# A change to a kernel

A Trainium2 kernel in Tile. Each change is traced through the code before it is run; then its result is given, and at the end why.

## The inputs

From the reference program:

~~~python
D_MODEL = 1024
BATCH = 1
SEQ = 512
DEPTH = 2
ATT_HEADS = 8
ATT_HEAD_DIM = 64
ATT_WIDTH = ATT_HEADS * ATT_HEAD_DIM
IDX_HEADS = 4
IDX_DIM = 64
TOPK_MAX = 256
Q_BLOCK = 128
M_HEADS = 4
M_HEAD_DIM = 128
M_WIDTH = M_HEADS * M_HEAD_DIM
CHUNK = 128
CONV_K = 4
D_FF = 2816
ROPE_THETA = 10000.0
EPS = 1e-6
IN_SIZES = (ATT_WIDTH, ATT_HEAD_DIM, ATT_HEAD_DIM, IDX_HEADS * IDX_DIM, IDX_DIM, IDX_HEADS, 2 * M_WIDTH, M_WIDTH, M_WIDTH, M_HEADS, M_HEADS)
IN_COLS = ATT_WIDTH + 2 * ATT_HEAD_DIM + IDX_HEADS * IDX_DIM + IDX_DIM + IDX_HEADS + 4 * M_WIDTH + 2 * M_HEADS
kernel_name = "hybrid_dsa_mlstm_macaron"
_drawn_inputs = setup_inputs
def setup_inputs(seed: int = 0) -> dict:
    key = jax.random.key(seed)
    keys = jax.random.split(key, 19)
    def nrm(k, shape, scale):
        return scale * jax.random.normal(k, shape, jnp.float32)
    mix_w = ATT_WIDTH + M_WIDTH
    return {
        "x": nrm(keys[0], (BATCH, SEQ, D_MODEL), 1.0),
        "ffn1_norm": 1.0 + nrm(keys[1], (DEPTH, D_MODEL), 0.02),
        "ffn1_w_gate": nrm(keys[2], (DEPTH, D_MODEL, D_FF), D_MODEL ** -0.5),
        "ffn1_w_up": nrm(keys[3], (DEPTH, D_MODEL, D_FF), D_MODEL ** -0.5),
        "ffn1_w_down": nrm(keys[4], (DEPTH, D_FF, D_MODEL), D_FF ** -0.5),
        "mix_norm": 1.0 + nrm(keys[5], (DEPTH, D_MODEL), 0.02),
        "w_in": nrm(keys[6], (DEPTH, D_MODEL, IN_COLS), D_MODEL ** -0.5),
        "conv_w": nrm(keys[7], (DEPTH, CONV_K, 1, 2 * M_WIDTH), CONV_K ** -0.5),
        "conv_b": nrm(keys[8], (DEPTH, 2 * M_WIDTH), 0.02),
        "gate_b": jnp.concatenate([nrm(keys[9], (DEPTH, M_HEADS), 0.1),
                                   3.0 + nrm(keys[10], (DEPTH, M_HEADS), 0.5)], axis=-1),
        "q_norm": 1.0 + nrm(keys[11], (DEPTH, ATT_HEAD_DIM), 0.02),
        "k_norm": 1.0 + nrm(keys[12], (DEPTH, ATT_HEAD_DIM), 0.02),
        "m_norm": 1.0 + nrm(keys[13], (DEPTH, M_HEADS, M_HEAD_DIM), 0.02),
        "w_out": nrm(keys[14], (DEPTH, mix_w, D_MODEL), mix_w ** -0.5),
        "ffn2_norm": 1.0 + nrm(keys[15], (DEPTH, D_MODEL), 0.02),
        "ffn2_w_gate": nrm(keys[16], (DEPTH, D_MODEL, D_FF), D_MODEL ** -0.5),
        "ffn2_w_up": nrm(keys[17], (DEPTH, D_MODEL, D_FF), D_MODEL ** -0.5),
        "ffn2_w_down": nrm(keys[18], (DEPTH, D_FF, D_MODEL), D_FF ** -0.5),
    }
def setup_inputs(seed=0):
    import zlib
    import numpy as np
    out = dict(_drawn_inputs(seed))
    spreads = {}
    factors = {'ffn1_norm': 3.039,
     'conv_b': 5.069,
     'q_norm': 8.0,
     'k_norm': 8.0,
     'm_norm': 4.462,
     'ffn2_norm': 4.321}
    for name, (base, spread) in spreads.items():
        noise = np.random.default_rng([zlib.crc32(name.encode()), seed]).standard_normal(out[name].shape)
        drawn = base * np.exp(spread * noise) if base else spread * noise
        out[name] = jnp.asarray(drawn.astype(out[name].dtype))
    for name, factor in factors.items():
        out[name] = (out[name] * factor).astype(out[name].dtype)
    return out
~~~

## The kernel

This version passes the check below. Parts that the changes do not touch are left out, as marked.

~~~python
import numpy as np
import concourse.bass as bass
import concourse.bacc as _bacc
import concourse.tile as tile
from concourse import bass_utils, mybir
F32 = mybir.dt.float32
F32R = mybir.dt.float32r
I32 = mybir.dt.int32
AF = mybir.ActivationFunctionType
ALU = mybir.AluOpType
AX = mybir.AxisListType
PSUM = bass.MemoryType.PSUM
P = 128
S = 512
D = 1024
DEPTH = 2
DFF = 2816
NKT = D // P
NB = S // P
FB = 256
NFB = DFF // FB
AH, AD = 8, 64
IH = 4
MH, MD = 4, 128
TOPK = 128
EPS = 1e-6
BIG = 1e30
FILL = -3.3e38
MARK = -3.4e38
UN = 1024
LAG = {"norm": 12, "prep": 3, "prep2": 4, "f0": 1, "q0": 12, "qprep": 5, "att": 2, "ml": 2, "hm": 9,
       "gates": 16, "ffn": 6, "ffn0": 8, "bc": 4, "g": 5, "fl": 1, "sc": 1, "attend": 3, "np": 1}
HEADS = (("o", 0), ("qk", 0), ("qk", 1), ("qk", 2), ("o", 1), ("qk", 3), ("o", 2), ("o", 3))
PLAIN = ((0, 0), (0, 1), (1, 0), (1, 1))
H = S // 2
WARM = 16
RAWS = 6
PRODUCTS = (("a11", "b11", 0, True), ("s2", "t2", 1, True), ("a12", "b21", 0, False), ("s1", "t1", 2, True),
            ("s3", "t3", 1, False), ("a22", "t4", 3, True), ("s4", "b22", 2, False))
DOWNS = {(1, 1): (), (5, 0): ((3, 0), (5, 1)), (5, 1): ((7, 2), (7, 3))}
START = (0, 4, 7)
POOLC = (0, 0)
PACE = {1: 2, 2: 1, 3: 1}
ORDER = (0, 1, 2, 3)
POOLU = tuple(range(4, 32))
GROUPS = [(0,)] + [(b, b + 1) for b in range(1, NFB, 2)]
BUFS = {"tmp": 4, "lg": 3, "pT": 2, "wi": 1, "wt": 1}
C_KI = 256
C_K = 320
C_W = 384
C_G = 388
C_V = 396
C_A = 460
class Trunk:
    def __init__(self, tc, t):
        self.tc = tc
        self.nc = tc.nc
        self.t = t
    def run(self):
        tc = self.tc
        with tc.tile_pool(name="const", bufs=1) as self.cp, \
             tc.tile_pool(name="wts", bufs=3) as self.wp, \
             tc.tile_pool(name="act", bufs=1) as self.ap_, \
             tc.tile_pool(name="tmp", bufs=4) as self.tp, \
             tc.tile_pool(name="sml", bufs=2) as self.sp, \
             tc.tile_pool(name="psm", bufs=4, space=PSUM) as self.pm, \
             tc.tile_pool(name="psa", bufs=3, space=PSUM) as self.pa:
            self.threads = []
            self.setup()
            with tc.manual_schedule(engines={mybir.EngineType.PE}):
                for l in range(DEPTH):
                    self.norm(self.g1[l], LAG["ffn"] if l else LAG["ffn0"])
                    self.ffn()
                    self.mixer(l)
                    self.norm(self.g2[l], LAG["ffn"])
                    self.ffn()
            for i in range(NKT):
                self.nc.sync.dma_start(self.t["out"][i], self.x[i])
    def spawn(self, gen, wait=0):
        self.threads.append([gen, wait])
    def tick(self):
        for th in list(self.threads):
            th[1] -= 1
            if th[1] <= 0:
                w = next(th[0], None)
                if w is None:
                    self.threads.remove(th)
                else:
                    th[1] = w
    def drain(self):
        while self.threads:
            self.tick()
    def join(self, flag):
        while not flag():
            self.tick()
    def setup(self):
        nc, cp, t = self.nc, self.cp, self.t
        self.x = []
        self.stream = []
        self.jobs = []
        self.last = []
        self.plan = self.ffn_plan()
        for l in range(DEPTH):
            self.ffn_units(l, "1")
            n0 = len(self.jobs)
            for u in range(4):
                self.add(t["w_a"][l, u], 2 * C_A)
# ... lines 108 to 110 left out
            for nm, h in HEADS:
                if nm == "o":
                    self.add(t["w_o"][l, h])
                else:
                    for i in range(2):
                        self.add(t["w_qk"][l, 2 * h + i])
            for u in range(8):
                self.add(t["w_out"][l, u])
            for i in POOLU:
                self.jobs[n0 + i] = self.jobs[n0 + i][:2] + (True,)
            self.ffn_units(l, "2")
        self.made = 0
# ... lines 123 to 126 left out
        for l in range(DEPTH):
            g = cp.tile([P, NKT], F32, name=f"g1_{l}", tag=f"g1_{l}")
            nc.scalar.dma_start(g, t["g1"][l])
            self.g1.append(g)
        for tag, shape, n in ([(f"y{c}{i}", [P, S], 1) for i in range(NKT) for c in "hl"] +
                              [("zah", [P, 4, S], 1), ("zal", [P, 4, S], 1), ("kT", [P, 4, S], 1),
                               ("qT", [P, AH, S], 1), ("s4a", [P, S], 4), ("s4b", [P, UN], 2)]):
            for _ in range(n):
                self.ap_.tile(shape, F32R, name=tag, tag=tag, bufs=n)
        warm = cp.tile([P, 1], F32, name="warm", tag="warm")
        nc.vector.memset(warm, 0.0)
        nc.scalar.activation(warm, warm, AF.Silu)
        self.ones = cp.tile([P, P], F32, name="ones", tag="ones")
        nc.gpsimd.memset(self.ones, 1.0)
        with self.tc.manual_schedule(engines={mybir.EngineType.PE}):
            ps = self.pa.tile([P, S], F32, name="aux", tag="aux")
            for _ in range(WARM):
                self.mm(ps[:, 0:P], self.ones, self.ones, True, True)
        with self.tc.high_priority(offset=20000):
            for i in range(NKT):
                xt = cp.tile([P, S], F32, name=f"x{i}", tag=f"x{i}")
                nc.sync.dma_start(xt, t["x"][i])
                self.x.append(xt)
                if i in START:
                    self.fetch()
        def const(nm, shape, src):
            c = cp.tile(shape, F32, name=nm, tag=nm)
            nc.sync.dma_start(c, src)
            return c
        self.zid = cp.tile([P, 3 * P], F32R, name="zid", tag="zid")
        z = self.tmp()[:, 0:3 * P]
        nc.sync.dma_start(z, t["ident"])
        nc.scalar.activation(self.zid, z, AF.Copy)
        z = self.zid.bitcast(F32)
        self.ident = z[:, P:2 * P]
        self.pick = cp.tile([32 + MH, MH], F32R, name="pick", tag="pick")
# ... lines 163 to 170 left out
    def ffn_plan(self):
        plan = [("U", 0, i) for i in range(4)]
        plan += [("U", 1, 0), ("U", 1, 1), ("D", 0, 0), ("D", 0, 1), ("U", 1, 2), ("U", 1, 3)]
        for gi in range(1, len(GROUPS)):
            for i, b in enumerate(GROUPS[gi]):
                if b == 1:
                    continue
                at = DOWNS.get((gi, i), ((3, 0), (5, 1)) if i == 0 else ((2, 2), (5, 3)))
                for p in range(7):
                    plan += [("D", gi - 1, u) for n, u in at if n == p]
                    plan.append(("Q", b, p))
                plan += [("D", gi - 1, u) for n, u in at if n == 7]
        return plan + [("D", len(GROUPS) - 1, u) for u in range(4)]
    def add(self, src, n=UN, dma=False):
        self.jobs.append((self.plain, (self.raw(src, n), n), dma))
    def raw(self, src, n=UN):
        self.stream.append((src, n))
        self.last.append(len(self.jobs))
        return len(self.stream) - 1
    def ffn_units(self, l, n):
        t = self.t
        for kind, b, i in self.plan:
            if kind == "U":
                m, u = PLAIN[i]
                self.add(t["w" + "gu"[m] + n][l, b, u], dma=b == 1 and (l > 0 or n == "2" or u == 1))
            elif kind == "D":
                self.add(t["wda" + n][l, i] if b == 0 else t["wdb" + n][l, b - 1, i], dma=b == 0)
            else:
                if i == 0:
                    q = {}
                form = PRODUCTS[i][0]
                new = {"a11": ("a11",), "s2": ("a21", "a22"), "a12": ("a12",)}.get(form, ())
                for nm in new:
                    q[nm] = self.raw(t["w" + "gu"[nm[1] == "2"] + n][l, b, int(nm[2]) - 1])
                for nm in {"s2": ("a11",), "s3": ("a11", "a21"), "a22": ("a22",), "s4": ("a12",)}.get(form, ()):
                    self.last[q[nm]] = len(self.jobs)
                self.jobs.append((self.form, (form, q), False))
    def fetch(self):
        src, n = self.stream[len(self.raws)]
        raw = self.wp.tile([P, UN], F32, name="raw", tag="raw", bufs=RAWS)
        self.nc.sync.dma_start(raw[:, :n], src)
        self.raws.append(raw)
    def got(self, i):
        while len(self.raws) <= i:
            self.fetch()
        return self.raws[i]
    def plain(self, i, n):
        return self.got(i)[:, :n]
    def form(self, nm, q):
        add, sub = ALU.add, ALU.subtract
        def comb(x, y, op, out=None):
            if out is None:
                out = self.ap_.tile([P, UN], F32, name="ws", tag="s4b", bufs=2)
            self.tc.keep_in_program_order(self.nc.gpsimd.tensor_tensor(out=out, in0=x, in1=y, op=op))
            return out
        if nm[0] == "a":
            return self.got(q[nm])
        if nm == "s2":
            q["s1"] = comb(self.got(q["a21"]), self.got(q["a22"]), add)
            q["s2"] = comb(q["s1"], self.got(q["a11"]), sub)
        elif nm == "s3":
            q["s3"] = comb(self.got(q["a11"]), self.got(q["a21"]), sub)
        elif nm == "s4":
            q["s4"] = comb(self.got(q["a12"]), q["s2"], sub, q["s2"])
        return q[nm]
    def unit(self, ahead=2):
        nc = self.nc
        while self.made < min(self.taken + 1 + ahead, len(self.jobs)):
            fn, args, pool = self.jobs[self.made]
            raw = fn(*args)
            n = raw.shape[-1]
            with self.tc.high_priority(offset=1000):
                hi = self.wp.tile([P, UN], F32R, name="whi", tag="whi")
                lo = self.wp.tile([P, UN], F32R, name="wlo", tag="wlo")
                nc.scalar.activation(hi[:, :n], raw, AF.Copy)
                if pool:
                    nc.scalar.activation(lo[:, :n], hi[:, :n].bitcast(F32), AF.Copy, scale=-1.0)
                    nc.gpsimd.dma_start(lo[:, :n], self.stream[args[0]][0], accum_op=ALU.add)
                else:
                    nc.vector.tensor_tensor(out=lo[:, :n], in0=raw, in1=hi[:, :n].bitcast(F32), op=ALU.subtract)
            self.made += 1
            self.loaded.append((hi, lo))
            while len(self.raws) < len(self.stream) and self.last[len(self.raws) - RAWS] < self.made:
                self.fetch()
        r = self.loaded[self.taken]
        self.loaded[self.taken] = None
        self.taken += 1
        return r
    def tmp(self, tag="tmp"):
        return self.tp.tile([P, S], F32, name=tag, tag=tag, bufs=BUFS[tag])
    def small(self, shape, nm):
        return self.sp.tile(shape, F32, name=nm, tag=nm)
    def mm(self, ps, lhsT, rhs, start, stop):
        self.nc.tensor.matmul(ps, lhsT, rhs, start=start, stop=stop)
    def mm3(self, ps, a, b, start, stop):
        self.mm(ps, a[0], b[0], start, False)
        self.mm(ps, a[0], b[1], False, False)
        self.mm(ps, a[1], b[0], False, stop)
    def rsqrt(self, ms, shape, out=None):
        nc = self.nc
        r = out if out is not None else self.small(shape, "rq_r")
        t = self.sp.tile(shape, I32, name="rq_t", tag="rq_t")
        e = self.small(shape, "rq_e")
        nc.vector.tensor_scalar(t, ms.bitcast(I32), 1, None, op0=ALU.logical_shift_right)
        nc.vector.tensor_scalar(r.bitcast(I32), t, -1, 0x5F3759DF, op0=ALU.mult, op1=ALU.add)
        for _ in range(3):
            nc.vector.scalar_tensor_tensor(e, r, -0.5, r, op0=ALU.mult, op1=ALU.mult)
            nc.vector.tensor_tensor(out=e, in0=e, in1=ms, op=ALU.mult)
            nc.vector.scalar_tensor_tensor(r, e, 1.5, r, op0=ALU.add, op1=ALU.mult)
        return r
    def norm(self, g, ffn=0):
# ... lines 282 to 284 left out
        if ffn:
            ya = [self.ap_.tile([P, 4, S], F32R, name=t, tag=t) for t in ("kT", "big")]
            yb = self.ap_.tile([P, 2, 4, S], F32R, name="qT", tag="qT")
        for i in range(NKT):
            if ffn:
                hi, lo = (ya[0][:, i, :], ya[1][:, i, :]) if i < 4 else (yb[:, 0, i - 4, :], yb[:, 1, i - 4, :])
            else:
                hi = self.ap_.tile([P, S], F32R, name=f"yh{i}", tag=f"yh{i}")
                lo = self.ap_.tile([P, S], F32R, name=f"yl{i}", tag=f"yl{i}")
# ... lines 294 to 302 left out
        self.rsb = self.ap_.tile([P, S], F32, name="rsb", tag="rsb")
# ... lines 304 to 306 left out
    def scale(self, acc):
        nc = self.nc
        ss = self.pa.tile([P, S], F32, name="aux", tag="aux")
# ... lines 310 to 318 left out
        bc = self.pa.tile([P, S], F32, name="aux", tag="aux")
        self.mm(bc, self.ones, dg, True, True)
        nc.scalar.activation(self.rsb, bc, AF.Copy)
        self.normed = True
        if self.gain is not None:
            self.rest = self.combine()
            next(self.rest)
    def combine(self):
        nc = self.nc
        self.yt = {}
        ys = [self.ap_.tile([P, 2, S], F32, name="ys", tag=t, bufs=n)
              for t, n in (("so", 2), ("so", 2), ("stk", 1), ("sc", 1))]
        def part(kh, sh):
            return [ys[2 * kh + p][:, :, sh * H:(sh + 1) * H] for p in range(2)]
        def scale(kh):
            for k in range(4 * kh, 4 * kh + 4):
                nc.vector.scalar_tensor_tensor(ys[k // 2][:, k % 2, :], self.x[k], self.gain[:, k:k + 1], self.rsb,
                                               op0=ALU.mult, op1=ALU.mult)
        def piece(pool, tag, bufs):
            return pool.tile([P, 2, H], F32, name="yc", tag=tag, bufs=bufs)
        def comb(out, x, y, eng):
            for p in range(2):
                eng.tensor_tensor(out=out[p], in0=x[p], in1=y[p], op=ALU.subtract)
        def op(tag, bufs=None):
            return self.ap_.tile([P, 2, H], F32R, name=tag, tag=tag, bufs=bufs)
        def split(nm, src, homes):
            self.yt[nm] = []
            for p in range(2):
                hi, lo = homes[2 * p:2 * p + 2]
                nc.scalar.activation(hi, src[p], AF.Copy)
                nc.vector.tensor_tensor(out=lo, in0=src[p], in1=hi.bitcast(F32), op=ALU.subtract)
                self.yt[nm].append((hi, lo))
        b11, b12, b21, b22 = [part(i, j) for i in range(2) for j in range(2)]
        t1 = [piece(self.tp, t, BUFS[t]) for t in ("wi", "wt")]
        t2 = [piece(self.ap_, "cv", 2) for _ in range(2)]
        scale(0)
        split("b11", b11, [op(t) for t in ("yh0", "yl0", "yh1", "yl1")])
        scale(1)
        comb(t1, b12, b11, nc.vector)
        comb(t2, b22, t1, nc.vector)
        split("t2", t2, [op(t) for t in ("yh2", "yl2", "yh3", "yl3")])
        split("b21", b21, [op(t) for t in ("yh4", "yl4", "yh5", "yl5")])
        comb(b12, b22, b12, nc.vector)
        comb(t2, t2, b21, nc.vector)
        split("t1", t1, [op(t) for t in ("yh6", "yl6", "yh7", "yl7")])
        yield
        split("t3", b12, [op("s4a", 4) for _ in range(4)])
        late = self.ap_.tile([P, 8, 2, H], F32R, name="qT", tag="qT")
        split("t4", t2, [late[:, i] for i in range(4)])
        split("b22", b22, [late[:, i] for i in range(4, 8)])
        yield
    def ffn(self):
        h = {}
        quad = None
        for kind, b, i in self.plan:
            gi = b if kind == "D" else (b + 1) // 2
            if kind != "D" and gi not in h:
                nf = 2 * len(GROUPS[gi])
                tags = ("zah", "zal") if gi % 2 else ("kT", "big")
                h[gi] = None
            if kind == "U":
                if i == 0:
                    ps = [[self.pm.tile([P, S], F32, name="mm", tag="mm") for _ in range(2)] for _ in range(2)]
                self.up_plain(ps, i)
                if i == 3:
                    if b == 0:
                        h[gi] = [self.ap_.tile([P, 2, S], F32R, name="h0", tag="s4b", bufs=2) for _ in range(2)]
                        with self.tc.high_priority(offset=500):
                            self.gate_plain(ps, h[gi])
                    else:
                        h[gi] = [self.ap_.tile([P, nf, S], F32R, name=t, tag=t) for t in tags]
                        next(self.rest)
                        with self.tc.high_priority(offset=500):
                            self.gate_plain(ps, h[gi])
            elif kind == "D":
                self.ffn_down(h[gi], 2 * len(GROUPS[gi]), i)
            else:
                if i == 0:
                    if h[gi] is None:
                        h[gi] = [self.ap_.tile([P, nf, S], F32R, name=t, tag=t) for t in tags]
                    quad = {}
                self.quad(quad, i, h[gi], 2 * (b - GROUPS[gi][0]))
    def up_plain(self, ps, i):
        m, u = PLAIN[i]
        hi, lo = self.unit()
        for k in range(4):
            for f in range(2):
                c = k * FB + f * P
                self.mm3(ps[m][f], (hi[:, c:c + P], lo[:, c:c + P]), self.y[u * 4 + k],
                         u == 0 and k == 0, u == 1 and k == 3)
            self.tick()
    def gate_plain(self, ps, h):
        nc = self.nc
        self.join(lambda: self.normed)
        gs = [self.tmp("lg") for _ in range(2)]
        for f in range(2):
            nc.vector.tensor_tensor(out=gs[f], in0=ps[0][f], in1=self.rsb, op=ALU.mult)
        for f in range(2):
            g = gs[f]
            nc.scalar.activation(g, g, AF.Silu)
            nc.vector.tensor_tensor(out=g, in0=g, in1=self.rsb, op=ALU.mult)
            t = self.tmp("pT")
            nc.vector.tensor_tensor(out=t, in0=ps[1][f], in1=g, op=ALU.mult)
            hi = h[0][:, f, :]
            nc.scalar.activation(hi, t, AF.Copy)
            nc.vector.tensor_tensor(out=h[1][:, f, :], in0=t, in1=hi.bitcast(F32), op=ALU.subtract)
    def quad(self, q, i, h, j):
        nc = self.nc
        nm, tn, bank, first = PRODUCTS[i]
        hi, lo = self.unit()
        if first:
            q[bank] = self.pm.tile([P, 2, H], F32, name="mm", tag="mm")
        ps = q[bank]
        for f in range(2):
            for k in range(4):
                c = slice(k * FB + f * P, k * FB + (f + 1) * P)
                y = self.yt[tn][k // 2]
                y = (y[0][:, k % 2, :], y[1][:, k % 2, :])
                for n, (a, r) in enumerate(((hi, y[0]), (hi, y[1]), (lo, y[0]))):
                    nc.tensor.matmul(ps[:, f, :], a[:, c], r, start=first and f == 0 and k == 0 and n == 0,
                                     stop=k == 3 and n == 2, skip_group_check=True)
            self.tick()
        def tile(tag):
            return self.tmp(tag).rearrange("p (f s) -> p f s", f=2)
        def put(g, u, sh):
            c = slice(sh * H, (sh + 1) * H)
            nc.vector.tensor_tensor(out=u, in0=u, in1=g, op=ALU.mult)
            nc.scalar.activation(h[0][:, j:j + 2, c], u, AF.Copy)
            nc.vector.tensor_tensor(out=h[1][:, j:j + 2, c], in0=u, in1=h[0][:, j:j + 2, c].bitcast(F32),
                                    op=ALU.subtract)
        with self.tc.high_priority(offset=300):
            self.assemble(q, nm, ps, tile, put)
    def assemble(self, q, nm, ps, tile, put):
        nc = self.nc
        if nm == "a11":
            q["q"] = tile("pT")
            nc.scalar.activation(q["q"], ps, AF.Copy)
        elif nm == "s2":
            q["u2"] = tile("lg")
            nc.vector.tensor_tensor(out=q["u2"], in0=ps, in1=q["q"], op=ALU.add)
        elif nm == "a12":
            q["g0"] = tile("pT")
            nc.scalar.activation(q["g0"], ps, AF.Silu)
        elif nm == "s3":
            q["u3"] = tile("lg")
            nc.vector.tensor_tensor(out=q["u3"], in0=ps, in1=q["q"], op=ALU.add)
            q["c22"] = tile("lg")
            nc.vector.tensor_tensor(out=q["c22"], in0=q[2], in1=q["u3"], op=ALU.add)
        elif nm == "a22":
            c21 = tile("tmp")
            nc.vector.tensor_tensor(out=c21, in0=q["u3"], in1=ps, op=ALU.subtract)
            put(q["g0"], c21, 0)
        elif nm == "s4":
            c12 = tile("tmp")
            nc.vector.tensor_tensor(out=c12, in0=ps, in1=q["u2"], op=ALU.add)
            nc.scalar.activation(c12, c12, AF.Silu)
            put(c12, q["c22"], 1)
    def ffn_down(self, h, nf, u):
        nc = self.nc
        w = UN // nf
        hi, lo = self.unit()
        for j in range(w // P):
            d = u * (w // P) + j
            ps = self.pa.tile([P, S], F32, name="aux", tag="aux")
            for f in range(nf):
                c = slice(f * w + j * P, f * w + (j + 1) * P)
                self.mm3(ps, (hi[:, c], lo[:, c]), (h[0][:, f, :], h[1][:, f, :]), f == 0, f == nf - 1)
                if f % 2:
                    self.tick()
            with self.tc.high_priority(offset=500):
                nc.vector.scalar_tensor_tensor(self.x[d], ps, 0.5, self.x[d], op0=ALU.mult, op1=ALU.add)
    def mixer(self, l):
        self.norm(self.gm[l])
        self.flips = 0
        self.fronted = False
        self.chosen = {0}
        self.conv = {}
# ... lines 496 to 504 left out
        self.join(lambda: self.fronted)
        self.so = {}
        for nm, h in HEADS:
            if nm == "o":
                self.proj_o(h)
            else:
                self.proj_qk(l, h, 0)
                self.proj_qk(l, h, 1)
# ... lines 513 to 517 left out
    def proj_tok(self, n):
        ps = [self.pm.tile([P, S], F32, name="mm", tag="mm") for _ in range(NB)]
        for u in range(4):
            hi, lo = self.unit()
            for b in range(NB):
                c = slice(b * P, (b + 1) * P)
                for k in range(2):
                    y = self.y[u * 2 + k]
                    w = slice(k * n, (k + 1) * n)
                    self.mm3(ps[b][:, :n], (y[0][:, c], y[1][:, c]), (hi[:, w], lo[:, w]),
                             u == 0 and k == 0, u == 3 and k == 1)
                self.tick()
        return ps
    def tables(self, row, c0, nm):
        nc = self.nc
        g = row[:, c0:c0 + AD].unsqueeze(1).to_broadcast([P, NB, AD])
        if nm == "ktab":
            t = self.tmp("wt").rearrange("p (b d) -> p b d", b=NB)
        else:
            t = self.ap_.tile([P, NB, 2 * AD], F32, name=nm, tag="hn")
# ... lines 538 to 547 left out
        return t
    def rotate(self, out, x, tab, n, tmp, eng):
        nc = self.nc
        def bc(a, m):
            return a.unsqueeze(1).to_broadcast([P, n, m])
        nc.vector.tensor_tensor(out=tmp, in0=x, in1=bc(tab[:, 0:AD], AD), op=ALU.mult)
        eng.tensor_tensor(out=out[:, :, 0:32], in0=x[:, :, 32:64], in1=bc(tab[:, AD:AD + 32], 32), op=ALU.mult)
        eng.tensor_tensor(out=out[:, :, 32:64], in0=x[:, :, 0:32], in1=bc(tab[:, AD + 32:2 * AD], 32),
                                op=ALU.mult)
        nc.vector.tensor_tensor(out=out, in0=out, in1=tmp, op=ALU.add)
    def proj_a(self, l):
        nc = self.nc
        row = self.ap_.tile([P, 136], F32, name="row", tag="row")
# ... lines 561 to 563 left out
        ps = self.proj_tok(C_A)
        a = self.ap_.tile([P, NB, C_V], F32, name="pa", tag="big")
        self.v = self.ap_.tile([P, NB, AD], F32, name="v", tag="v")
# ... lines 567 to 576 left out
        self.w = self.ap_.tile([P, NB, IH], F32, name="widx", tag="widx")
        nc.vector.tensor_scalar(self.w, a[:, :, C_W:C_W + IH], IH ** -0.5 * AD ** -0.5, None, op0=ALU.mult)
        self.gp = self.ap_.tile([P, NB, 2 * MH], F32, name="gp", tag="gp")
        nc.vector.tensor_tensor(out=self.gp, in0=a[:, :, C_G:C_G + 8],
                                in1=row[:, 128:136].unsqueeze(1).to_broadcast([P, NB, 8]), op=ALU.add)
        self.qiT = self.ap_.tile([P, IH, S], F32R, name="qiT", tag="zah")
        self.kT = self.ap_.tile([P, 4, S], F32R, name="kT", tag="kT")
        self.spawn(self.front(a, rk, ktab))
        self.spawn(self.gates(), LAG["gates"])
    def front(self, a, rk, ktab):
        nc = self.nc
        sts = []
        def prep(b):
# ... lines 590 to 599 left out
            pair = self.ap_.tile([P, 2, 4, P], F32R, name="stk", tag="so", bufs=2)
# ... lines 601 to 610 left out
        scs = self.ap_.tile([P, 9 * P], F32, name="sc", tag="sc")
# ... lines 612 to 632 left out
        self.spawn(self.select())
    def stack(self, src, st):
        nc = self.nc
        nc.scalar.activation(st[:, :, 0:AD], src, AF.Copy)
        nc.vector.tensor_tensor(out=st[:, :, AD:P], in0=src, in1=st[:, :, 0:AD].bitcast(F32), op=ALU.subtract)
        return st
    def flip(self, st, dst, g, b):
        nc = self.nc
        pt = self.pa.tile([P, 4, P], F32, name="aux", tag="aux")
        for j in range(0, 4, 2):
            self.mm(pt[:, j:j + 2, :], st[:, j, :], self.zid[:, P:3 * P], True, False)
            self.mm(pt[:, j:j + 2, :], st[:, j + 1, :], self.zid[:, 0:2 * P], False, True)
        with self.tc.high_priority(offset=2000):
            nc.scalar.activation(dst[:, g:g + 4, b * P:(b + 1) * P], pt, AF.Copy)
    def gates(self):
# ... lines 648 to 663 left out
        ps = self.pa.tile([P, S], F32, name="aux", tag="aux")
# ... lines 665 to 667 left out
        b = self.ap_.tile(n, F32, name="g_b", tag="g_b")
# ... lines 669 to 671 left out
        self.u = self.ap_.tile(n, F32, name="g_u", tag="g_u")
        nc.vector.tensor_tensor(out=self.u, in0=gp[:, :, 0:MH], in1=b, op=ALU.subtract)
        yield LAG["g"]
        pu = self.pa.tile([P, S], F32, name="aux", tag="aux")
        for c in range(NB):
            nc.tensor.transpose(pu[0:MH, c * P:(c + 1) * P], self.u[:, c, :], self.ident)
        with self.tc.high_priority(offset=2000):
# ... lines 679 to 690 left out
        self.mhl = self.ap_.tile([32 + MH, S], F32R, name="g_m", tag="g_m")
# ... lines 692 to 695 left out
        pt = self.pa.tile([P, S], F32, name="aux", tag="aux")
# ... lines 697 to 702 left out
        self.em = self.ap_.tile(n, F32, name="g_em", tag="g_em")
        nc.scalar.activation(self.em, mt, AF.Exp, scale=-1.0)
        self.mpb = self.ap_.tile([P, MH, NB], F32, name="g_mpb", tag="g_mpb")
        nc.vector.tensor_copy(self.mpb, pt[:, 16:32].rearrange("p (h c) -> p h c", c=NB))
    def proj_q(self, l):
        nc = self.nc
        ps = self.proj_tok(512)
        self.qT = self.ap_.tile([P, AH, S], F32R, name="qT", tag="qT")
        qa = []
        for b in range(NB):
            qa.append(self.ap_.tile([P, S], F32, name="qa", tag="s4a", bufs=4))
            nc.scalar.activation(qa[b], ps[b], AF.Copy, scale=self.rs[:, b:b + 1])
        self.spawn(self.qprep(qa))
    def qprep(self, qa):
        nc = self.nc
        ms = self.sp.tile([P, NB, AH], F32, name="qms", tag="qms", bufs=1)
# ... lines 719 to 724 left out
        rqs = self.rsqrt(ms, [P, NB, AH], out=self.sp.tile([P, NB, AH], F32, name="qrs", tag="qrs", bufs=1))
        for b in range(NB):
# ... lines 727 to 733 left out
            pair = self.ap_.tile([P, 2, 4, P], F32R, name="stk", tag="stk")
# ... lines 735 to 742 left out
    def score(self, qb, h, sc):
# ... lines 744 to 746 left out
        ps = self.pa.tile([P, S], F32, name="aux", tag="aux")
# ... lines 748 to 771 left out
    def attention(self):
        nc = self.nc
        zh = self.ap_.tile([P, 4, S], F32R, name="zah", tag="zah")
        zl = self.ap_.tile([P, 4, S], F32R, name="zal", tag="zal")
        self.zatt = (zh, zl)
        live = []
        heads = [(qb, h) for qb in ORDER for h in range(AH)]
        at = None
        step = 0
        while heads or live or at:
            if at:
                qb, a = at
                at = None
                tt = self.pa.tile([P, 4, P], F32, name="aux", tag="aux")
# ... lines 786 to 791 left out
            if live and live[0]["at"] + 1 + LAG["att"] <= step and "pT" in live[0]:
                it = live.pop(0)
                qb, h, nk = it["qb"], it["h"], it["qb"] + 1
                if h == 0:
                    op = self.pa.tile([P, S], F32, name="op", tag="op", bufs=1)
# ... lines 797 to 807 left out
            for it in live:
                if "pT" not in it and it["at"] + LAG["att"] <= step:
                    nk = it["qb"] + 1
                    n = nk * P
                    pt = self.pa.tile([P, S], F32, name="aux", tag="aux")
# ... lines 813 to 818 left out
            if heads and heads[0][0] in self.chosen and heads[0][0] < self.flips:
# ... lines 820 to 824 left out
                ps = self.pa.tile([P, S], F32, name="aux", tag="aux")
# ... lines 826 to 836 left out
    def proj_v(self):
        nc = self.nc
        ps = self.proj_tok(512)
        self.va = self.ap_.tile([P, NB, MH, MD + 1], F32, name="va", tag="big")
        nc.gpsimd.memset(self.va[:, :, :, MD:MD + 1], 1.0)
        for b in range(NB):
            nc.scalar.activation(self.va[:, b, :, 0:MD], ps[b].rearrange("p (h d) -> p h d", d=MD), AF.Copy,
                                 scale=self.rs[:, b:b + 1])
    def proj_chan(self):
        hi, lo = self.unit()
        ps = self.pm.tile([P, S], F32, name="mm", tag="mm")
        for k in range(NKT):
            c = slice(k * P, (k + 1) * P)
            self.mm3(ps, (hi[:, c], lo[:, c]), self.y[k], k == 0, k == NKT - 1)
            if k % 2:
                self.tick()
        return ps
    def proj_o(self, h):
        nc = self.nc
        ps = self.proj_chan()
        if h % 2 == 0:
            self.so2 = self.ap_.tile([P, 2, S], F32, name="so", tag="so", bufs=2)
        so = self.so2[:, h % 2, :]
        nc.vector.tensor_tensor(out=so, in0=ps, in1=self.rsb, op=ALU.mult)
        nc.scalar.activation(so, so, AF.Tanh, scale=0.5)
        self.so[h] = so
    def proj_qk(self, l, h, i):
        nc = self.nc
        ps = self.proj_chan()
        raw = self.ap_.tile([P, S + 4], F32, name="cv", tag="cv", bufs=2)
        nc.gpsimd.memset(raw[:, 0:3], 0.0)
        with self.tc.high_priority(offset=1500):
            nc.vector.tensor_tensor(out=raw[:, 3:3 + S], in0=ps, in1=self.rsb, op=ALU.mult)
            w = self.cw[l][:, i * MH + h, :]
            if i == 0:
                self.qk = self.ap_.tile([P, 2, S], F32, name="qk", tag="s4b", bufs=2)
# ... lines 873 to 887 left out
    def mlstm(self, l, h):
# ... lines 889 to 893 left out
        mb = self.pm.tile([P, S], F32, name="mm", tag="mm")
        self.mm(mb, self.pick[:, h:h + 1].to_broadcast([32 + MH, P]), self.mhl, True, True)
        wi = self.tmp("wi")
# ... lines 897 to 899 left out
        wt = self.tmp("wt")
# ... lines 901 to 906 left out
        st = self.pm.tile([P, S], F32, name="mm", tag="mm")
# ... lines 908 to 913 left out
        nc.vector.scalar_tensor_tensor(sw, st, dsc, wt, op0=ALU.mult, op1=ALU.mult)
        qw = q
        nc.gpsimd.tensor_tensor(out=qw[:, P:S], in0=q[:, P:S], in1=wi[:, P:S], op=ALU.mult)
        kp = self.pm.tile([P, S], F32, name="mm", tag="mm")
# ... lines 918 to 925 left out
        pc = self.pm.tile([P, NB - 1, MD + 1], F32, name="mm", tag="mm")
# ... lines 927 to 929 left out
        for c in range(NB - 1):
            nx = self.sp.tile([P, MD + 1], F32, name="cst", tag="cst", bufs=3)
# ... lines 932 to 938 left out
        hn = self.ap_.tile([P, NB, MD + 1], F32, name="hn", tag="hn")
        for c in range(0, NB, 2):
            np_ = self.pm.tile([P, 2, MD + 1], F32, name="mm", tag="mm")
# ... lines 942 to 964 left out
        hm = self.ap_.tile([P, NB, MD], F32, name="hm", tag="s4a", bufs=4)
# ... lines 966 to 970 left out
        pt = self.pa.tile([P, S], F32, name="aux", tag="aux")
# ... lines 972 to 974 left out
        nc.vector.scalar_tensor_tensor(zt, self.so[h], 1.0, pt, op0=ALU.add, op1=ALU.mult)
        zh = self.ap_.tile([P, S], F32R, name=f"yh{h + 4}", tag=f"yh{h + 4}")
        zl = self.ap_.tile([P, S], F32R, name=f"yl{h + 4}", tag=f"yl{h + 4}")
        g = self.mn[l][:, h:h + 1]
        nc.scalar.activation(zh, zt, AF.Copy, scale=g)
        nc.vector.scalar_tensor_tensor(zl, zt, g, zh.bitcast(F32), op0=ALU.mult, op1=ALU.subtract)
        self.z[h] = (zh, zl)
    def out_proj(self, z):
        nc = self.nc
        for u in range(4):
            hi, lo = self.unit()
            for j in range(2):
                d = 2 * u + j
                ps = self.pm.tile([P, S], F32, name="mm", tag="mm")
# ... lines 989 to 994 left out
def trunk(tc, t):
    Trunk(tc, t).run()
# ... lines 997 to 1000 left out
    def cols(w):
        return c(w.reshape(DEPTH, 2, 4, P, NFB, FB).transpose(0, 4, 1, 3, 2, 5)).reshape(DEPTH, NFB, 2, P, UN)
    def pairs(w, n):
        return c(w.reshape(DEPTH, 4, 2, P, n).transpose(0, 1, 3, 2, 4)).reshape(DEPTH, 4, P, 2 * n)
    def gains(g):
        return c(g.reshape(DEPTH, NKT, P).transpose(0, 2, 1))
# ... lines 1007 to 1039 left out
_KERNEL_INPUTS = ["x", "ffn1_norm", "ffn1_w_gate", "ffn1_w_up", "ffn1_w_down", "mix_norm", "w_in", "conv_w",
                  "conv_b", "gate_b", "q_norm", "k_norm", "m_norm", "w_out", "ffn2_norm", "ffn2_w_gate",
                  "ffn2_w_up", "ffn2_w_down"]
def kernel(**inputs):
    t = layouts(**{k: np.asarray(inputs[k]) for k in _KERNEL_INPUTS})
    nc = _bacc.Bacc("TRN2", target_bir_lowering=False, num_devices=1,
                    dynamic_dma_scratch_size=4096)
    aps = {k: nc.dram_tensor(f"{k}_dram", v.shape, mybir.dt.from_np(v.dtype), kind="ExternalInput").ap()
           for k, v in t.items()}
    aps["out"] = nc.dram_tensor("out_0_dram", (NKT, P, S), F32, kind="ExternalOutput").ap()
    with tile.TileContext(nc) as tc:
        trunk(tc, aps)
    r = bass_utils.run_bass_kernel_spmd(nc, [{f"{k}_dram": v for k, v in t.items()}], core_ids=[0])
    o = r.results[0]["out_0_dram"]
    return np.ascontiguousarray(o.reshape(D, S).T).reshape(1, S, D)
~~~

## The check

Each version is built for the chip and then run in the instruction-level simulator with its race detector on. The run must end, and the outputs must be finite and agree with the reference within bounds. A version can fail by a data race, a semaphore race, a deadlock, NaN or inf, wrong values, a read of memory that it has not written, or a refusal by the build. The simulator fills memory that was never written with NaN and refuses most reads of bytes that still belong to an earlier tile. Tile gives a tile its slot at its first write; tiles of one tag take their slots in the order in which the code first writes them, while other ready work may be reordered; a deadlock over slots is found when the kernel is built.

## Change 1, to the kernel above

~~~diff
--- before.py
+++ after.py
@@ -37,7 +37,9 @@
 RAWS = 6
 PRODUCTS = (("a11", "b11", 0, True), ("s2", "t2", 1, True), ("a12", "b21", 0, False), ("s1", "t1", 2, True),
             ("s3", "t3", 1, False), ("a22", "t4", 3, True), ("s4", "b22", 2, False))
-DOWNS = {(1, 1): (), (5, 0): ((3, 0), (5, 1)), (5, 1): ((7, 2), (7, 3))}
+CHUNKS = {0: ((2, 0, 0), (4, 0, 1), (7, 1, 0)), 1: ((4, 1, 1),)}
+LASTCH = {0: ((2, 0, 0), (4, 0, 1)), 1: ((7, 1, 0), (7, 1, 1))}
+FORMS = ("b11", "t1", "b21", "t2", "t3", "t4", "b22")
 START = (0, 4, 7)
 POOLC = (0, 0)
 PACE = {1: 2, 2: 1, 3: 1}
@@ -95,7 +97,7 @@
             self.tick()
     def setup(self):
         nc, cp, t = self.nc, self.cp, self.t
-        self.x = []
+        self.x, self.x2 = [], []
         self.stream = []
         self.jobs = []
         self.last = []
@@ -144,9 +146,10 @@
                 self.mm(ps[:, 0:P], self.ones, self.ones, True, True)
         with self.tc.high_priority(offset=20000):
             for i in range(NKT):
-                xt = cp.tile([P, S], F32, name=f"x{i}", tag=f"x{i}")
-                nc.sync.dma_start(xt, t["x"][i])
-                self.x.append(xt)
+                if i % 2 == 0:
+                    self.x2.append(cp.tile([P, 2, S], F32, name=f"x{i}", tag=f"x{i}"))
+                self.x.append(self.x2[-1][:, i % 2, :])
+                nc.sync.dma_start(self.x[i], t["x"][i])
                 if i in START:
                     self.fetch()
         def const(nm, shape, src):
@@ -175,11 +178,11 @@
             for i, b in enumerate(GROUPS[gi]):
                 if b == 1:
                     continue
-                at = DOWNS.get((gi, i), ((3, 0), (5, 1)) if i == 0 else ((2, 2), (5, 3)))
-                for p in range(7):
-                    plan += [("D", gi - 1, u) for n, u in at if n == p]
-                    plan.append(("Q", b, p))
-                plan += [("D", gi - 1, u) for n, u in at if n == 7]
+                at = () if gi == 1 else (LASTCH if gi == len(GROUPS) - 1 else CHUNKS)[i]
+                for p in range(8):
+                    plan += [("S", gi - 1, (u, c)) for n, u, c in at if n == p]
+                    if p < 7:
+                        plan.append(("Q", b, p))
         return plan + [("D", len(GROUPS) - 1, u) for u in range(4)]
     def add(self, src, n=UN, dma=False):
         self.jobs.append((self.plain, (self.raw(src, n), n), dma))
@@ -195,6 +198,18 @@
                 self.add(t["w" + "gu"[m] + n][l, b, u], dma=b == 1 and (l > 0 or n == "2" or u == 1))
             elif kind == "D":
                 self.add(t["wda" + n][l, i] if b == 0 else t["wdb" + n][l, b - 1, i], dma=b == 0)
+            elif kind == "S":
+                u, part = i
+                if part == 0:
+                    d = {"x": self.raw(t["wdb" + n][l, b - 1, 2 * u])}
+                    self.jobs.append((self.dform, ("x", d), False))
+                    d["y"] = self.raw(t["wdb" + n][l, b - 1, 2 * u + 1])
+                    self.jobs.append((self.dform, ("w1", d), False))
+                else:
+                    self.last[d["x"]] = len(self.jobs)
+                    self.jobs.append((self.dform, ("w2", d), False))
+                    self.last[d["y"]] = len(self.jobs)
+                    self.jobs.append((self.dform, ("a22", d), False))
             else:
                 if i == 0:
                     q = {}
@@ -216,6 +231,25 @@
         return self.raws[i]
     def plain(self, i, n):
         return self.got(i)[:, :n]
+    def dform(self, nm, d):
+        add, sub = ALU.add, ALU.subtract
+        if nm == "x":
+            return self.got(d["x"])
+        x, y = self.got(d["x"]), self.got(d["y"])
+        a11, a12, a21, a22 = x[:, :S], x[:, S:], y[:, :S], y[:, S:]
+        if nm == "a22":
+            return a22
+        def comb(out, p, q, op):
+            self.tc.keep_in_program_order(self.nc.gpsimd.tensor_tensor(out=out, in0=p, in1=q, op=op))
+        w = self.ap_.tile([P, UN], F32, name="wd", tag={"w1": "stk", "w2": "sc"}[nm])
+        if nm == "w1":
+            d["w1"] = w
+            comb(w[:, S:], a21, a22, add)
+            comb(w[:, :S], w[:, S:], a11, sub)
+        else:
+            comb(w[:, :S], a11, a21, sub)
+            comb(w[:, S:], a12, d["w1"][:, :S], sub)
+        return w
     def form(self, nm, q):
         add, sub = ALU.add, ALU.subtract
         def comb(x, y, op, out=None):
@@ -370,34 +404,131 @@
     def ffn(self):
         h = {}
         quad = None
+        self.hform = {}
+        self.ring = None
+        last = len(GROUPS) - 1
         for kind, b, i in self.plan:
-            gi = b if kind == "D" else (b + 1) // 2
-            if kind != "D" and gi not in h:
-                nf = 2 * len(GROUPS[gi])
-                tags = ("zah", "zal") if gi % 2 else ("kT", "big")
-                h[gi] = None
+            gi = b if kind in "DS" else (b + 1) // 2
             if kind == "U":
                 if i == 0:
                     ps = [[self.pm.tile([P, S], F32, name="mm", tag="mm") for _ in range(2)] for _ in range(2)]
                 self.up_plain(ps, i)
                 if i == 3:
                     if b == 0:
-                        h[gi] = [self.ap_.tile([P, 2, S], F32R, name="h0", tag="s4b", bufs=2) for _ in range(2)]
+                        h[b] = [self.ap_.tile([P, 2, S], F32R, name="h0", tag="s4b", bufs=2) for _ in range(2)]
                         with self.tc.high_priority(offset=500):
-                            self.gate_plain(ps, h[gi])
+                            self.gate_plain(ps, h[b])
                     else:
-                        h[gi] = [self.ap_.tile([P, nf, S], F32R, name=t, tag=t) for t in tags]
                         next(self.rest)
+                        self.ring = [self.ap_.tile([P, 2, 2, 2, H], F32R, name="hf", tag=t)
+                                     for t in ("zah", "zal", "kT", "big")]
+                        h[b] = self.stage()
                         with self.tc.high_priority(offset=500):
-                            self.gate_plain(ps, h[gi])
+                            self.gate_plain(ps, None, h[b])
+                            self.first(gi, h[b])
             elif kind == "D":
-                self.ffn_down(h[gi], 2 * len(GROUPS[gi]), i)
+                self.ffn_down([h[k] for k in GROUPS[gi]], 2 * len(GROUPS[gi]), i)
+            elif kind == "S":
+                self.down_quad(gi, *i)
             else:
                 if i == 0:
-                    if h[gi] is None:
-                        h[gi] = [self.ap_.tile([P, nf, S], F32R, name=t, tag=t) for t in tags]
                     quad = {}
-                self.quad(quad, i, h[gi], 2 * (b - GROUPS[gi][0]))
+                    if gi < last:
+                        h[b] = self.stage()
+                    else:
+                        h[b] = [self.ap_.tile([P, 2, S], F32R, name="hl", tag=t, bufs=n)
+                                for t, n in ((("so", 2), ("so", 2)) if b == GROUPS[gi][0] else (("stk", 1), ("sc", 1)))]
+                self.quad(quad, i, gi, b, h)
+    def stage(self):
+        return self.ap_.tile([P, 2, 2, H], F32, name="he", tag="so", bufs=2)
+    def hsplit(self, gi, nm, src):
+        nc = self.nc
+        n = (7 * gi + FORMS.index(nm)) % 8
+        t = self.ring[n // 2][:, n % 2]
+        nc.scalar.activation(t[:, 0], src, AF.Copy)
+        nc.vector.tensor_tensor(out=t[:, 1], in0=src, in1=t[:, 0].bitcast(F32), op=ALU.subtract)
+        self.hform[gi, nm] = t
+    def piece(self, tag):
+        return self.tmp(tag).rearrange("p (f s) -> p f s", f=2)
+    def first(self, gi, e):
+        self.hsplit(gi, "b11", e[:, 0])
+        t1 = self.piece("wi")
+        self.nc.gpsimd.tensor_tensor(out=t1, in0=e[:, 1], in1=e[:, 0], op=ALU.subtract)
+        self.hsplit(gi, "t1", t1)
+        self.t1 = t1
+    def second(self, gi, e1, e2, sh):
+        nc = self.nc
+        if sh == 0:
+            self.hsplit(gi, "b21", e2[:, 0])
+            return
+        t2 = self.piece("wt")
+        nc.vector.tensor_tensor(out=t2, in0=e2[:, 1], in1=self.t1, op=ALU.subtract)
+        self.hsplit(gi, "t2", t2)
+        nc.gpsimd.tensor_tensor(out=e1[:, 1], in0=e2[:, 1], in1=e1[:, 1], op=ALU.subtract)
+        self.hsplit(gi, "t3", e1[:, 1])
+        nc.gpsimd.tensor_tensor(out=e2[:, 0], in0=t2, in1=e2[:, 0], op=ALU.subtract)
+        self.hsplit(gi, "t4", e2[:, 0])
+        self.hsplit(gi, "b22", e2[:, 1])
+    def down_quad(self, gi, u, part):
+        nc = self.nc
+        rows = self.x2[2 * u:2 * u + 2]
+        def x(r, sh):
+            return rows[r][:, :, sh * H:(sh + 1) * H]
+        def add(r, sh, v, eng, op=ALU.add):
+            eng.tensor_tensor(out=x(r, sh), in0=x(r, sh), in1=v, op=op)
+        def bank(tag):
+            return self.pa.tile([P, 2, H], F32, name=tag, tag=tag, bufs=1 if tag == "op" else None)
+        def mul(w, o, nm, ps, first):
+            hi, lo = w
+            t = self.hform[gi, nm]
+            for j in range(2):
+                for k in range(2):
+                    c = slice(o + k * FB + j * P, o + k * FB + (j + 1) * P)
+                    for n, (a, r) in enumerate(((hi, 0), (hi, 1), (lo, 0))):
+                        nc.tensor.matmul(ps[:, j, :], a[:, c], t[:, r, k, :],
+                                         start=first and j == 0 and k == 0 and n == 0,
+                                         stop=k == 1 and n == 2, skip_group_check=True)
+                self.tick()
+        def tile(tag):
+            return self.ap_.tile([P, 2, H], F32, name="dq", tag=tag, bufs=2 if tag == "cv" else None)
+        if part == 0:
+            d = self.dq = {}
+            w = self.unit()
+            d[0] = bank("aux")
+            mul(w, 0, "b11", d[0], True)
+            with self.tc.high_priority(offset=300):
+                d["q"] = tile("cv")
+                nc.scalar.activation(d["q"], d[0], AF.Copy)
+            v = self.unit()
+            d[1] = bank("aux")
+            mul(v, 0, "t2", d[1], True)
+            with self.tc.high_priority(offset=300):
+                u2 = tile("hn")
+                nc.vector.tensor_tensor(out=u2, in0=d[1], in1=d["q"], op=ALU.add)
+                add(0, 1, u2, nc.gpsimd)
+            d[2] = bank("aux")
+            mul(v, S, "t1", d[2], True)
+            mul(w, S, "b21", d[0], False)
+            with self.tc.high_priority(offset=300):
+                add(0, 0, d[0], nc.vector)
+        else:
+            d = self.dq
+            w = self.unit()
+            mul(w, 0, "t3", d[1], False)
+            with self.tc.high_priority(offset=300):
+                u3 = tile("cv")
+                nc.vector.tensor_tensor(out=u3, in0=d[1], in1=d["q"], op=ALU.add)
+                add(1, 1, d[2], nc.vector)
+                add(1, 0, u3, nc.gpsimd)
+                add(1, 1, u3, nc.gpsimd)
+            v = self.unit()
+            d[3] = bank("op")
+            mul(v, 0, "t4", d[3], True)
+            with self.tc.high_priority(offset=300):
+                add(1, 0, d[3], nc.vector, ALU.subtract)
+            mul(w, S, "b22", d[2], False)
+            with self.tc.high_priority(offset=300):
+                add(0, 1, d[2], nc.vector)
     def up_plain(self, ps, i):
         m, u = PLAIN[i]
         hi, lo = self.unit()
@@ -407,7 +538,7 @@
                 self.mm3(ps[m][f], (hi[:, c:c + P], lo[:, c:c + P]), self.y[u * 4 + k],
                          u == 0 and k == 0, u == 1 and k == 3)
             self.tick()
-    def gate_plain(self, ps, h):
+    def gate_plain(self, ps, h, e=None):
         nc = self.nc
         self.join(lambda: self.normed)
         gs = [self.tmp("lg") for _ in range(2)]
@@ -417,12 +548,16 @@
             g = gs[f]
             nc.scalar.activation(g, g, AF.Silu)
             nc.vector.tensor_tensor(out=g, in0=g, in1=self.rsb, op=ALU.mult)
+            if e is not None:
+                nc.vector.scalar_tensor_tensor(e[:, :, f, :], ps[1][f].rearrange("p (h s) -> p h s", h=2), 0.5,
+                                               g.rearrange("p (h s) -> p h s", h=2), op0=ALU.mult, op1=ALU.mult)
+                continue
             t = self.tmp("pT")
             nc.vector.tensor_tensor(out=t, in0=ps[1][f], in1=g, op=ALU.mult)
             hi = h[0][:, f, :]
             nc.scalar.activation(hi, t, AF.Copy)
             nc.vector.tensor_tensor(out=h[1][:, f, :], in0=t, in1=hi.bitcast(F32), op=ALU.subtract)
-    def quad(self, q, i, h, j):
+    def quad(self, q, i, gi, b, h):
         nc = self.nc
         nm, tn, bank, first = PRODUCTS[i]
         hi, lo = self.unit()
@@ -441,11 +576,19 @@
         def tile(tag):
             return self.tmp(tag).rearrange("p (f s) -> p f s", f=2)
         def put(g, u, sh):
+            if gi < len(GROUPS) - 1:
+                e = h[b]
+                nc.vector.scalar_tensor_tensor(e[:, sh], u, 0.5, g, op0=ALU.mult, op1=ALU.mult)
+                if b == GROUPS[gi][1]:
+                    self.second(gi, h[b - 1], e, sh)
+                elif sh:
+                    self.first(gi, e)
+                return
             c = slice(sh * H, (sh + 1) * H)
+            hi, lo = h[b]
             nc.vector.tensor_tensor(out=u, in0=u, in1=g, op=ALU.mult)
-            nc.scalar.activation(h[0][:, j:j + 2, c], u, AF.Copy)
-            nc.vector.tensor_tensor(out=h[1][:, j:j + 2, c], in0=u, in1=h[0][:, j:j + 2, c].bitcast(F32),
-                                    op=ALU.subtract)
+            nc.scalar.activation(hi[:, :, c], u, AF.Copy)
+            nc.vector.tensor_tensor(out=lo[:, :, c], in0=u, in1=hi[:, :, c].bitcast(F32), op=ALU.subtract)
         with self.tc.high_priority(offset=300):
             self.assemble(q, nm, ps, tile, put)
     def assemble(self, q, nm, ps, tile, put):
@@ -482,7 +625,7 @@
             ps = self.pa.tile([P, S], F32, name="aux", tag="aux")
             for f in range(nf):
                 c = slice(f * w + j * P, f * w + (j + 1) * P)
-                self.mm3(ps, (hi[:, c], lo[:, c]), (h[0][:, f, :], h[1][:, f, :]), f == 0, f == nf - 1)
+                self.mm3(ps, (hi[:, c], lo[:, c]), [v[:, f % 2, :] for v in h[f // 2]], f == 0, f == nf - 1)
                 if f % 2:
                     self.tick()
             with self.tc.high_priority(offset=500):
~~~

### Trace

1. Hunks in order.
- Constants: `CHUNKS`, `LASTCH`, `FORMS` replace `DOWNS`.
- `setup`: `x` becomes views of four `[P,2,S]` tiles `x2`.
- `ffn_plan`: middle groups get "S" chunks; "D" stays for groups 0 and 5.
- `ffn_units`, `dform`: four jobs per two raws; GpSimd combinations on tags `stk`, `sc`.
- `ffn`, `stage`, `hsplit`, `first`, `second`: 8-entry ring on `zah`, `zal`, `kT`, `big`; stages on `so`; `wi`, `wt`.
- `down_quad`: PSUM `aux` three tiles, `op` one; SBUF `cv`, `hn`.
- `gate_plain`, `put`, `ffn_down`: new destinations and indexing.

2. Plan. GROUPS = (0),(1,2),(3,4),(5,6),(7,8),(9,10). Block 2 has `at = ()`. Blocks 3-4 carry S(1), 5-6 S(2), 7-8 S(3), 9-10 S(4); then D(5). Chunk (u,part) order is (0,0),(0,1),(1,0),(1,1) in both tables. Each chunk adds two jobs and calls `self.unit()` twice, so the counts agree.

3. Weight layout. The old `ffn_down` with nf=4 has w=256, and column `f*w + j*P` of unit u feeds `x[2u+j]`. So `x[:, :S]` is f=0,1 (first block) and `x[:, S:]` is f=2,3. Raw 2u gives `x[4u..4u+1]` = `x2[2u]`, raw 2u+1 gives `x2[2u+1]`. In `mul`, `o + k*FB + j*P` matches this. `layouts` is left out and is unchanged by the diff.

4. Algebra. w1 = [S2|S1] with S1=a21+a22, S2=S1-a11; w2 = [S3|S4] with S3=a11-a21, S4=a12-S2. T1=b12-b11, T2=b22-T1, T3=b22-b12, T4=T2-b21. Products: M1=a11·b11, M2=a12·b21, M3=S4·b22, M4=a22·T4, M5=S1·T1, M6=S2·T2, M7=S3·T3.
- C11: `d[0]`=M1+M2.
- C12: u2=M1+M6, plus `d[2]`=M5+M3.
- C21: u3=M1+M6+M7, minus M4.
- C22: M5, read before "b22" accumulates, plus u3.
These are the Winograd sums. The 0.5 moves into `e`, and `add` uses no further factor. In `second`, `e2[:,0] = t2 - e2[:,0]` overwrites b21 after its split, and Tile orders that.

5. Accumulation flags. Each `[P,2,H]` fp32 tile is 2 KiB, one bank. `start` is set only at j=0,k=0,n=0; j=1 uses columns 256-511. The Trainium skill, "PSUM — Partial Sum Buffer", states that the first flagged matmul clears the whole bank's bits, so later groups on other columns overwrite, and that a synchronised mid-group read is allowed. The later `first=False` calls find the bits set and add.

6. Does a ring entry get overwritten while still needed? n=(7gi+idx)%8. Group 1: b11→7, t1→0, b21→1, t2→2, t3→3, t4→4, b22→5. Group 2: b11→6, t1→7, b21→0, t2→1, t3→2, t4→3, b22→4.
- Block 3, Q6, `first(2)` writes 6 (free) and 7 (b11 of group 1). Chunk (1,0) sits at position 7, after Q(3,6) in the plan, and reads `hform[1,"b11"]`, entry 7, a view of the same ring tile.
- Plan order: p=6 appends Q(3,6); p=7 appends S(1,(1,0)). In Q(3,6), nm="s4" calls `put(c12, q["c22"], 1)`; b=3 is not `GROUPS[2][1]`=4, sh=1, so `self.first(2, e)` runs inside it.
- `hsplit(2,"t1")`: n=(14+1)%8=7. `hsplit(1,"b11")`: n=(7+0)%8=7. The two coincide.
- So S(1,(1,0)) `mul(w, 0, "b11", d[0], True)` is written after the overwrite. Tile sees a read after write on one live tile and orders it; M1 for u=1 becomes a11·T1(group 2). M1 enters all four quadrants of `x[4..7]`.
- Same pattern at gi=3: t1→22%8=6 = b11 of group 2; gi=4: t1→29%8=5 = b11 of group 3 (21%8=5). S(4) is unaffected, because group 5 writes no ring entry. Three groups per FFN put wrong, finite terms into half the rows.

7. Remaining ring uses. Block 4: chunk (1,1) at position 4 reads t3, t4, b22 (3,4,5) before Q5 writes entry 0 and Q6 writes 1-4. No further clash there.

8. Can the build stop earlier on slots? Ring allocation: `kT` and `big` hold `ya` from `norm`, read by U(1,*), all issued before the ring. First writes: entry 7 (`big`), 0 (`zah`) after U(1,3). D(0,*) precede, and `h0` is on `s4b`. `qT` passes to `late` as before.
- `so` (2): combine's `ys[0]`, `ys[1]` are read up to the splits in `next(self.rest)`, which is called before `stage()`. h[1] then h[2] take the slots; h[3] is first written in Q(3,5), after `second(1)` has read h[1]. h[9] needs both slots at Q(9,5); h[7], h[8] are finished at Q(8,6).
- `wi`, `wt` (1): combine's `t1` is released after split "t1". `self.t1` of group g is last read in `second`, before `first(g+1)`.
- `cv` (2): combine's `t2` pair is freed by split "t4". q(u0), u3(u0), q(u1), u3(u1) rotate, each q released after its u3 read.

9. `stk` and `sc` against the last group. h[10] uses `stk`, `sc`, first written in `put` at Q(10,5), read only by D(5,*). S(4,(1,0)) and (1,1) come at position 7 of block 10, with jobs x, w1, w2, a22. `unit` makes jobs up to taken+2. Jobs: Q4=J, Q5=J+1, Q6=J+2, x=J+3, w1=J+4, w2=J+5.
- At Q5's `unit`, taken=J+1, so made reaches J+4 exclusive: x only. Then `put` writes `hi` (`stk`) and `lo` (`sc`).
- At Q6's `unit`, w1 is made: a `wd` tile on `stk` with one slot, first written after h[10]'s `hi`.
- The `wd` tile needs the slot that h[10] hi holds until D(5,*) matmuls read it. Those follow S(4,(1,0)) on TensorE under `manual_schedule`, and S(4,(1,0)) `mul(v, 0, "t2", ...)` needs the split of w1.
- Tile creation order is the same: h[10] tiles at Q(10,0), `wd` later. Pool `act` has bufs=1, and h[10] names 1 explicitly.
- Even with TensorE reordered, `whi`/`wlo` (3 slots, first written in code order) put w1's split before the D(5) units, so D(5) matmuls wait on w1, which waits on D(5). The w2 tile on `sc` closes the same cycle. Also `d["w1"]` is read by w2's comb.
This is a slot cycle with no line to break it.

10. Recheck of the plan for step 9: `LASTCH[1] = ((7, 1, 0), (7, 1, 1))`, gi=5=len-1, i=1, b=10. Tags for b=10: `b == GROUPS[gi][0]` is false, giving `(("stk", 1), ("sc", 1))`. `dform` tags: `{"w1": "stk", "w2": "sc"}`. The count of jobs holds: min(taken+1+2) at Q5 is J+4, jobs through J+3.

11. PSUM slots. `aux` (3): d0, d1, d2 fill all three between parts; Q products use `mm`; `op` has its own bank, 4+3+1=8. The next part 0 reuses `aux` after part 1 releases. `norm` and `scale` are partly left out; `normed` is joined in `gate_plain` before any S chunk.

12. Operands. GpSimd `add` calls read `u2`, `u3`, `x`, all SBUF; `add` calls with a PSUM operand go to `nc.vector` with one PSUM input. Ring tiles are 8 KiB per partition, equal to the old `[P,4,S]`; `wd` is 4 KiB, equal to `ys`. Job "a22" has n=512 and `mul` with o=0 reads columns 0-511, all written. `last[d["y"]]` and `last[d["x"]]` are extended to their final jobs.

13. Ranking. The ring clash of step 6 would give wrong values at run time. The cycle of step 9 on `stk`/`sc` in block 10 holds on every schedule and is met while the kernel is built, so it comes first. The forecast is a deadlock found at build.

Verdict before the run: it deadlocks (chance of passing: 2 in 100).

### Result

The version deadlocked.

~~~text
DeadlockException: Deadlock detected!
Tile row_14529 (needed by I-14530, InstDMACopy from kernel.py::704) is waiting for a slot of tag 'row' (without tag= or offset=, a tile's tag is its name) of pool 'act' (bufs=1); all of that tag's slots are held by row_4097.
Tile g_m_15349 (needed by I-15350, InstTensorScalarPtr from kernel.py::835) is waiting for a slot of tag 'g_m' (without tag= or offset=, a tile's tag is its name) of pool 'act' (bufs=1); all of that tag's slots are held by g_m_4917.
Tile raw_3783 (needed by I-3784, InstDMACopy from kernel.py::226) is waiting for a slot of tag 'raw' (without tag= or offset=, a tile's tag is its name) of pool 'wts' (bufs=6); all of that tag's slots are held by raw_3403, raw_3437, raw_3609, raw_3611, raw_3643, raw_3675.
Tile wd_3739 (needed by I-3740, InstTensorTensor from kernel.py::243) is waiting for a slot of tag 'stk' of pool 'act' (bufs=1); all of that tag's slots are held by hl_3539.
If the tiles on a line above must be live at the same time, raise bufs= for their tag or give some of them another tag.
  line 1193, in kernel: with tile.TileContext(nc) as tc:
~~~

## Trying a fix

Step 9 found it: wd_3739 is the `w1` tile of S(4,(1,0)), waiting for tag `stk`, held by hl_3539, block 10's `hi`. Both late chunks must be made before block 10's first `put`. Step 6's ring clash, a second fault, needs middle chunk (1,0) before `first`.

~~~diff
--- before.py
+++ after.py
@@ -38,6 +38,6 @@
 PRODUCTS = (("a11", "b11", 0, True), ("s2", "t2", 1, True), ("a12", "b21", 0, False), ("s1", "t1", 2, True),
             ("s3", "t3", 1, False), ("a22", "t4", 3, True), ("s4", "b22", 2, False))
-CHUNKS = {0: ((2, 0, 0), (4, 0, 1), (7, 1, 0)), 1: ((4, 1, 1),)}
-LASTCH = {0: ((2, 0, 0), (4, 0, 1)), 1: ((7, 1, 0), (7, 1, 1))}
+CHUNKS = {0: ((2, 0, 0), (4, 0, 1), (6, 1, 0)), 1: ((4, 1, 1),)}
+LASTCH = {0: ((2, 0, 0), (4, 0, 1)), 1: ((2, 1, 0), (4, 1, 1))}
 FORMS = ("b11", "t1", "b21", "t2", "t3", "t4", "b22")
 START = (0, 4, 7)
~~~

Both `wd` tiles are now written before `hl` claims `stk` and `sc`, and their readers precede D(5). Middle chunk (1,0) reads `b11` before `first` overwrites its entry. Recounting the six `raw` slots finds each one's last job before the fetch that reuses it, and `aux` still holds three banks. What remains is the rounding of the new products, which top-k selection may amplify, and the left-out lines. Chance of passing: 82 in 100.

The patched version passed the check.

The run confirms that the changes to the two tables, three positions in all, together clear the deadlock and give correct values; neither table's change was run alone, and the patched version was not run on a chip. The patch cures both faults by order. It gives up the place of two chunks after block 10's last product. Other tags for block 10's `hl`, with slots free at that point, would also do for the deadlock.

## Why change 1 failed

The rule comes from the check's description of Tile: a tile takes its slot at its first write, and tiles of one tag do so in the order of the code. With one slot, the second tile waits for the first one's last reader, so that reader must not depend on the second tile. Before the change there was no `wd`, and group 5 kept its operands on `zah` and `zal`.

On a chip. The build stops while the instructions are being ordered, so no program exists and nothing reaches a chip.

The trace in hindsight. Step 9 decided it, and the job count in step 10 recounts correctly. Step 11 is false where it says that d0, d1 and d2 fill all three `aux` slots between parts: `d[0]` is last read by `add(0, 0, d[0], nc.vector)` at the end of part 0, so only `d[1]` and `d[2]` are held until part 1. Step 9's "read only by D(5,*)" omits the read of `hi` in `put` that forms `lo`. Neither changes the verdict.

Of the two tags, the message names only `stk`; the `sc` cycle for w2 follows from the code and was not run alone.

The ring clash of step 6 recounts: (14+1)%8 = 7 = (7+0)%8. Its wrong values were not run, because the build stopped first. In the patched version chunk (1,0) of a middle group stands before Q6, whose `put` calls `first`, so "b11" is read before its entry is overwritten.

Step 3 rested partly on the left-out `layouts`, step 11 on `norm` and `scale`.

To carry over. When a change makes two tiles share a one-slot tag, place each tile's first write and last read on the plan, counting the lookahead of `unit`. Check the special-cased last group separately, since a holder closes a cycle when its last reader must come after the waiting tile's write or readers, by data or by the order of a queue.
